# A change to a kernel

A Trainium2 kernel in Tile. Each change is traced through the code before it is run; then its result is given, and at the end why.

## The inputs

From the reference program:

~~~python
D_MODEL = 1024
BATCH = 1
SEQ = 256
DEPTH = 1
D_MIX = D_MODEL
D_CONV = D_MIX // 2
CONV_GROUPS = 8
D_GLA = D_MIX - D_CONV
GLA_HEADS = 4
HEAD_V = D_GLA // GLA_HEADS
HEAD_K = HEAD_V // 2
D_GLA_K = GLA_HEADS * HEAD_K
GATE_RANK = 16
GATE_NORMALIZER = 16.0
CHUNK = 64
D_FF = 2816
CONV_WIDTH = 3
EPS = 1e-6
SPLIT_SIZES = (D_CONV, D_CONV, D_CONV,
               D_GLA_K, D_GLA_K, D_GLA, D_GLA,
               GATE_RANK, GATE_RANK)
D_IN = sum(SPLIT_SIZES)
QBLK = 128
P_DIM = 256
MLA_HEADS = 8
Q_LORA = 256
KV_LORA = 128
NOPE_D = 64
ROPE_D = 32
V_D = 64
ROPE_THETA = 10000.0
ML_HEADS = 4
ML_HD = 128
ML_W = ML_HEADS * ML_HD
CONV_K = 4
MIX_W = MLA_HEADS * V_D + ML_W
IN_W = Q_LORA + KV_LORA + ROPE_D + ML_W + ML_W + ML_HEADS + ML_HEADS
N_GROUPS = 4
EXPERTS_PER_GROUP = 8
N_EXPERTS = N_GROUPS * EXPERTS_PER_GROUP
TOP_K = 2
D_EXPERT = 256
MOE_BLK = 128
_drawn_inputs = setup_inputs
def setup_inputs(seed=0):
    out = dict(first_inputs(seed))
    for name, value in second_inputs(seed + 1).items():
        if name != "x":
            out[name + "_2"] = value
    return out
def setup_inputs(seed=0):
    import zlib
    import numpy as np
    out = dict(_drawn_inputs(seed))
    spreads = {}
    factors = {'gate_bias_fwd': 2.871,
     'gate_bias_bwd': 2.804,
     'q_norm_g_2': 8.0,
     'kv_norm_g_2': 7.984,
     'conv_b_2': 3.882,
     'b_igate_2': 64.0,
     'mh_norm_g_2': 13.791,
     'ml_skip_2': 24.863,
     'b_router_group_2': 64.0,
     'b_router_expert_2': 42.057,
     'norm_ple_g_2': 64.0,
     'norm_ffn_g_2': 6.189}
    for name, (base, spread) in spreads.items():
        noise = np.random.default_rng([zlib.crc32(name.encode()), seed]).standard_normal(out[name].shape)
        drawn = base * np.exp(spread * noise) if base else spread * noise
        out[name] = jnp.asarray(drawn.astype(out[name].dtype))
    for name, factor in factors.items():
        out[name] = (out[name] * factor).astype(out[name].dtype)
    return out
~~~

## The kernel

This version passes the check below. Parts that the changes do not touch are left out, as marked.

~~~python
import collections
import itertools
import math
from contextlib import ExitStack
import numpy as np
import concourse.bass as bass
import concourse.tile as tile
from concourse import mybir
FT = mybir.dt.float32
FR = mybir.dt.float32r
BF = mybir.dt.bfloat16
I32 = mybir.dt.int32
U32 = mybir.dt.uint32
AF = mybir.ActivationFunctionType
OP = mybir.AluOpType
AX = mybir.AxisListType
PSUM = bass.MemoryType.PSUM
T = 256
D = 1024
KT = 8
FF = 22
EPS = 1e-6
QUADS = (0, 4, 6, 8, 10, 12, 14)
IN_QUADS = ((0, 4), (8, 24))
BUSY = 3
# ... lines 26 to 32 stand in the diff
    for name, n in (("g_mix", 8), ("g_ffn", 8), ("conv_a", 12),
                    ("gate_bias", 4), ("head_norm", 1), ("g_mix2", 8), ("g_q", 2),
                    ("g_kv", 1), ("conv_w", 16), ("conv_b", 4), ("mh_norm", 4), ("ml_skip", 4),
                    ("g_moe", 8), ("g_ple", 8), ("gate_if", 2), ("rope", 4)):
        COLS[name] = (at, n)
        at += n
    return at
NCOL = _col_layout()
WARM = 10
class Act:
# ... lines 43 to 60 left out
    def activation(self, out, in_, func, **kw):
# ... lines 62 to 65 left out
        if name:
            if self.load is not None:
                self.order(i.ins, self.load)
            self.users.append(i.ins)
        return i
class Kern:
    def __init__(self, ctx, tc, I, out):
        self.ctx, self.tc, self.I, self.out = ctx, tc, I, out
        self.keep = None
        self.nc = tc.nc
        self.V, self.A, self.PE, self.SP, self.G = self.nc.vector, Act(tc), self.nc.tensor, self.nc.sync, self.nc.gpsimd
    def col(self, name, i=0, rows=slice(None)):
        at, n = COLS[name]
        return self.cols[rows, at + i:at + i + 1]
    def split(self, hl, src, scale=None, eng=None):
        h, l = hl if isinstance(hl, tuple) else (hl[:, 0], hl[:, 1])
        if scale is None:
            a = self.A.activation(h, src, AF.Copy)
            v = (eng or self.V).tensor_tensor(l, src, h.bitcast(FT), op=OP.subtract)
        else:
            a = self.A.activation(h, src, AF.Copy, scale=scale)
            v = self.V.scalar_tensor_tensor(l, src, scale, h.bitcast(FT), op0=OP.mult, op1=OP.subtract)
        return a, v
    def two(self, name, shape):
        return [self.lp.tile(shape, FR, name=name, tag=f"hlA{i}") for i in range(2)]
# ... lines 91 to 94 left out
    def mm(self, ps, lhsT, rhs, first=True, last=True):
        return self.kept(self.PE.matmul(ps, lhsT, rhs, start=first, stop=last, skip_group_check=True))
    def warm(self, n, ps=None):
        ps = ps or self.bank()
        for _ in range(n):
            self.mm(ps, self.onb, self.onb[:, None].to_broadcast([128, 4, 128]))
        return ps
    def kept(self, i):
# ... lines 103 to 112 left out
    def bank(self, name="mm"):
        return self.pp.tile([128, 512], FT, name=name, tag="mm", bufs=4)
    def stream_init(self, raw, hl):
        self.raw_bufs, self.hl_bufs = raw, hl
        self.pages, self.where = [], []
        self.n_load = self.n_prep = self.n_take = 0
        self.raw_t, self.hl_t, self.raw_loads = {}, {}, []
        for _ in range(3):
            self.G.memset(self.wring.tile([128, 2, 1024], FR, name="hl", tag="hl", bufs=hl)[0:1, 0, 0:1].bitcast(FT), 0.0)
    def stream_add(self, dram, n_units):
        for u in range(n_units):
            if u % 2 == 0:
                self.pages.append((dram[u // 2], min(2, n_units - u)))
            self.where.append((len(self.pages) - 1, u % 2))
    def _load(self):
        j = self.n_load
        if j < len(self.pages):
            src, n = self.pages[j]
            t = self.raws.tile([128, 2048], FT, name="raw", tag="raw", bufs=self.raw_bufs)
            if j:
                self.raw_loads.append(self.SP.dma_start(t[:, 0:n * 1024], src[:, 0:n * 1024]))
# ... lines 134 to 137 left out
    def _prep(self, eng=None):
# ... lines 139 to 142 left out
        if u < self.n_first and u % 5 == 4:
            hl = self.b1.tile([128, 2, 1024], FR, name="hx", tag="hx")
        else:
            hl = self.wring.tile([128, 2, 1024], FR, name="hl", tag="hl", bufs=self.hl_bufs)
        for a in (0, 512) if u == 0 else (0,):
            b = 512 if u == 0 else 1024
            self.prepared = self.split(hl[:, :, a:a + b], self.raw_t[pg][:, i * 1024 + a:i * 1024 + a + b], eng=eng)
        self.hl_t[u] = hl
        self.n_prep += 1
        if i == self.pages[pg][1] - 1:
            del self.raw_t[pg]
            while self.n_load < min(len(self.pages), pg + 1 + self.raw_bufs):
                self._load()
    def take(self):
# ... lines 157 to 160 left out
        return self.hl_t.pop(u)
    def pump(self, after=(), most=4, eng=None, ahead=None):
        ahead = ahead or (4 if self.n_take < self.n_first - 5 else 3)
        for _ in range(min(most, self.n_take + ahead - self.n_prep, len(self.where) - self.n_prep)):
            self._prep(eng)
            self.keep_after(self.prepared, after)
# ... lines 167 to 169 left out
    def strips(self, extra=None, bank=None):
        bank = bank or self.bank
        ps = [bank(), bank()]
        for j in range(4):
            w = self.take().rearrange("p a (k n) -> p a k n", k=2)
            for k in range(2):
# ... lines 176 to 181 left out
                for i, (wh, x) in enumerate(passes):
                    for s in range(4):
                        self.last_mm = self.mm(ps[s // 2][:, (s % 2) * T:(s % 2 + 1) * T],
                                               w[:, wh, k, s * 128:(s + 1) * 128], x[:, kt],
                                               kt + i == 0 and s % 2 == 0, kt + i == KT + 1)
# ... lines 187 to 197 left out
    def run(self):
        tc, ctx = self.tc, self.ctx
        self.const = ctx.enter_context(tc.tile_pool(name="const", bufs=1))
        self.pp = ctx.enter_context(tc.tile_pool(name="psum", bufs=1, space=PSUM))
# ... lines 202 to 211 left out
        self.lp = ctx.enter_context(tc.tile_pool(name="long", bufs=1, reuse_waits="tile"))
# ... lines 213 to 215 left out
        with tc.tile_pool(name="b1", bufs=1) as self.b1:
# ... lines 217 to 221 left out
    def consts(self, done):
        V, G, c = self.V, self.G, self.const
# ... lines 224 to 226 left out
        G.iota(jp, pattern=[[1, 128]], base=0, channel_multiplier=-1)
        self.ident = c.tile([128, 128], FT, name="ident")
        v(V.tensor_scalar(self.ident, jp, 0, None, op0=OP.is_equal))
        self.ident1 = self.bm.tile([128, 128], FT, name="ident1")
        v(V.tensor_scalar(self.ident1, self.ident, 1.0, None, op0=OP.add))
        self.upper = self.bm.tile([128, 128], I32, name="upper")
        v(V.tensor_scalar(self.upper, jp, 0, None, op0=OP.is_gt))
        self.upb = c.tile([128, 128], BF, name="upb")
        v(V.tensor_scalar(self.upb, jp, 0, None, op0=OP.is_gt))
        G.memset(self.onesh, 1.0 / 128)
    def mixer(self, bm_cm):
        V, A, G, PE, SP = self.V, self.A, self.G, self.PE, self.SP
        I, b1, c, bm = self.I, self.b1, self.const, self.bm
        mm, mm3, col = self.mm, self.mm3, self.col
# ... lines 241 to 268 left out
        xHL = self.two("xHL", [128, KT, T])
# ... lines 270 to 272 left out
        for kt in range(KT):
# ... lines 274 to 280 left out
        for kt in range(0, KT, 2):
# ... lines 282 to 302 left out
        V.scalar_tensor_tensor(q, pq, 0.125, rb_b2, op0=OP.mult, op1=OP.mult)
        V.tensor_tensor(k, pk, rb_b2, op=OP.mult)
        self.consts(V.tensor_tensor(rb2, rb, rb, op=OP.mult))
# ... lines 306 to 364 left out
        ps = [[self.acc() for r in range(2)] for d in range(2)]
        at = bm.tile([128, 2, 2, 2, 128], FT, name="at")
# ... lines 367 to 416 left out
        V.tensor_tensor(gcr, pc, rb2_b2, op=OP.mult)
        V.tensor_tensor(u0, pv_, gcr, op=OP.mult)
# ... lines 419 to 445 left out
        V.tensor_tensor(gcr, pc, rb2_b2, op=OP.mult)
        pv_, pb = self.strips()
        V.tensor_tensor(u1, pv_, gcr, op=OP.mult)
# ... lines 449 to 453 left out
        for n, kt in enumerate(order[:6]):
            self.rows_product(acc, [self.take()], [yHL[kt // 4][:, :, kt % 4]], n == 0, False)
            self.pump()
        hls = [self.take(), self.take()]
        self.pump(most=1)
        self.rows_product(acc, hls, [yHL[kt // 4][:, :, kt % 4] for kt in order[6:]], False, True)
        xHL = self.two("xHL2", [128, KT, T])
# ... lines 461 to 467 left out
    def boundary(self, acc, g_row, g_next, xHL, fill):
        V, A, b1, col, x = self.V, self.A, self.b1, self.col, self.x
        y = b1.tile([128, 4, 512], FT, name="y", tag="w8")
        ss = b1.tile([128, 4], FT, name="ss", tag="ss")
        r = b1.tile([128, 2], FT, name="rp", tag="rp", bufs=2)
        before = {}
        def seq(eng, i):
            if eng in before:
                A.order(i.ins, before[eng].ins)
            before[eng] = i
            return i
        half = [slice(0, 512), slice(512, 1024)]
        def factor(t):
            for n in range(2):
                i = 2 * t + n
                seq("A", A.activation(y[:, i], acc[t][n], AF.Square, accum_out=ss[:, i:i + 1]))
            s, rt = ss[:, 2 * t:2 * t + 1], r[:, t:t + 1]
            seq("V", V.tensor_tensor(s, s, ss[:, 2 * t + 1:2 * t + 2], op=OP.add))
            seq("A", A.activation(rt, s, AF.Ln, bias=self.epsc[:, 0:1], scale=1.0 / D))
            seq("A", A.activation(rt, rt, AF.Exp, scale=-0.5))
        def added(t, n):
            i = 2 * t + n
            seq("V", V.scalar_tensor_tensor(y[:, i], acc[t][n], r[:, t:t + 1], g_row[:, half[n]], op0=OP.mult, op1=OP.mult))
            seq("V", V.tensor_tensor(x[:, t, half[n]], y[:, i], x[:, t, half[n]], op=OP.add))
        banks = {}
        def transposed(t, kts):
            for kt in kts:
                if kt // 2 not in banks:
                    banks[kt // 2] = self.acc("xt")
                at = (kt % 2) * T + t * 128
                self.PE.transpose(banks[kt // 2][:, at:at + 128], x[:, t, kt * 128:(kt + 1) * 128], self.ident)
        def of(kt):
            return banks[kt // 2][:, (kt % 2) * T:(kt % 2 + 1) * T]
        def high(kt):
            return seq("A", A.activation(xHL[0][:, kt], of(kt), AF.Copy, scale=col(g_next, kt)))
        def low(kt):
            return seq("V", V.scalar_tensor_tensor(xHL[1][:, kt], of(kt), col(g_next, kt), xHL[0][:, kt].bitcast(FT),
                                                   op0=OP.mult, op1=OP.subtract))
# ... lines 506 to 516 left out
        for kt in range(4):
            high(kt)
        seq("A", next(fill))
        for kt in range(4):
# ... lines 521 to 523 left out
        for kt in range(4, KT):
# ... lines 525 to 540 left out
        ps = self.bank()
        before = self.last_mm
# ... lines 543 to 554 left out
    def feed_forward(self):
        V, A, b1, tc = self.V, self.A, self.b1, self.tc
# ... lines 557 to 566 left out
        for n in range(NG + 1):
# ... lines 568 to 589 left out
            if n:
                a = aHL.pop(n - 1)
                if n == NG:
                    hls = [self.take(), self.take()]
# ... lines 594 to 606 left out
        xHL = self.two("x2HL", [128, KT, T])
# ... lines 608 to 612 left out
    def consts2(self, ff, done):
        V, A, G, SP, c, b2c, I, col = self.V, self.A, self.G, self.SP, self.const, self.b2c, self.I, self.col
# ... lines 615 to 622 left out
        at = COLS["g_moe"][0]
# ... lines 624 to 627 left out
        cs = self.cs = b2c.tile([128, T], FT, name="cs")
# ... lines 629 to 634 left out
        V.tensor_scalar(kk[r], kk[r], 12582912.0, None, op0=OP.add)
# ... lines 636 to 676 left out
    def block2(self):
        tc = self.tc
        V, A, G, PE, SP = self.V, self.A, self.G, self.PE, self.SP
        mm, mm3, col = self.mm, self.mm3, self.col
# ... lines 681 to 686 left out
        r3, cs = self.r3, self.cs
# ... lines 688 to 706 left out
        V.tensor_tensor(fz[g], pmi[g, 0], r3[g], op=OP.mult)
# ... lines 708 to 716 left out
        def compressed():
            pss = self.bank()
# ... lines 719 to 745 left out
        for b, ps in enumerate(self.strips(lambda kt: compressed() if kt == 4 else None, bank=self.acc)):
# ... lines 747 to 755 left out
        for b, ps in enumerate(pz):
# ... lines 757 to 855 left out
        def ml_scores(h):
# ... lines 857 to 862 left out
            if not ams:
                late.append(b2.tile([128, 4, 384], FT, name="late", tag="qT"))
# ... lines 865 to 931 left out
        list(ml_out(0))
# ... lines 933 to 940 left out
        hls = []
        def part(t, n, kts, c0=0, c1=512):
            ts, ns = slice(t * 128, (t + 1) * 128), slice(n * 512 + c0, n * 512 + c1)
            for kt in kts:
                mm3(acc[t][n][:, c0:c1], yH[:, kt, ts], yL[:, kt, ts], hls[kt][:, 0, ns], hls[kt][:, 1, ns], kt == 0,
                    kt == KT - 1)
        for kt in range(4):
            hls.append(self.take())
            for t in range(2):
                for n in range(2):
                    part(t, n, (kt,))
# ... lines 952 to 967 left out
        hls += [self.take() for _ in range(4)]
# ... lines 969 to 972 left out
        for kts in ((4, 5), (6, 7)):
            for n in range(2):
                part(0, n, kts)
# ... lines 976 to 979 left out
        part(1, 0, (4,))
        part(1, 1, (4,))
        part(1, 0, (5, 6))
        for n in range(2):
            self.x3_columns(0, n)
        part(1, 0, (7,))
        self.x3_rows(1, 0)
        self.x3_squares(1, 0, self.x3T[:, 1])
        part(1, 1, (5,))
        self.x3_logits(0, range(KT))
        self.x3_columns(1, 0)
        part(1, 1, (6, 7))
        pts = [self.bank(), self.bank()]
        seq = self.seq
# ... lines 994 to 997 left out
        for k in (0, 2):
            seq(V, self.x3_rows(1, 1, k * 128, k * 128 + 256))
            seq(A, A.activation(self.x3T[:, 0, k:k + 2].rearrange("p k m -> p (k m)"), self.x3[:, 1, 512 + k * 128:768 + k * 128],
                                AF.Square, accum_out=self.ss[:, 3 + k // 2:4 + k // 2]))
# ... lines 1002 to 1004 left out
        seq(V, V.tensor_tensor(self.ss[:, 3:4], self.ss[:, 3:4], self.ss[:, 4:5], op=OP.add))
# ... lines 1006 to 1008 left out
        self.x3_logits(1, range(4, KT))
# ... lines 1010 to 1012 left out
    def seq(self, e, i, n=None):
        for j in [i] if n is None else itertools.islice(i, n):
            if e in self.seqs:
                self.A.order(j.ins, self.seqs[e].ins)
            self.seqs[e] = j
    def x3_init(self, ps):
        self.x3_ps = ps
        self.x3 = self.x
        self.x3T = self.raws.tile([128, 2, KT, 128], FT, name="x3T", tag="raw", bufs=self.raw_bufs)
        self.ss = self.lp.tile([128, 5], FT, name="ss")
# ... lines 1023 to 1026 left out
        self.A.order(self.G.iota(p, pattern=[[0, 1]], base=0, channel_multiplier=1,
                                 allow_small_or_imprecise_dtypes=True).ins, self.summed.ins)
        self.V.tensor_scalar(q, p, 32.0, None, op0=OP.is_ge)
        for edge in (64.0, 96.0):
            self.V.scalar_tensor_tensor(q, p, edge, q, op0=OP.is_ge, op1=OP.add)
        self.V.scalar_tensor_tensor(q, q, 224.0, p, op0=OP.mult, op1=OP.add)
        self.V.tensor_scalar(r, p, 64.0, 192.0, op0=OP.is_ge, op1=OP.mult)
        self.V.tensor_tensor(r, r, p, op=OP.add)
        self.own = {True: q, False: r}
        self.pw = self.lp.tile([128, 32], FT, name="pw")
        for e in range(8):
            self.A.order(self.G.memset(self.pw[:, e::8], 0.5 ** e).ins, self.folded.ins)
    def x3_rows(self, t, n, c0=0, c1=512):
        at = self.x3[:, t, n * 512 + c0:n * 512 + c1]
        return self.V.tensor_tensor(at, self.x3_ps[t][n][:, c0:c1], at, op=OP.add)
    def x3_squares(self, t, n, junk):
        return self.A.activation(junk[:, 4 * n:4 * n + 4].rearrange("p k m -> p (k m)"),
                                 self.x3[:, t, n * 512:(n + 1) * 512], AF.Square, accum_out=self.ss[:, 2 * t + n:2 * t + n + 1])
    def x3_factor(self, t):
        s1, r = self.ss[:, 2 * t:2 * t + 1], self.r4[:, t:t + 1]
        i = [self.V.tensor_tensor(s1, s1, self.ss[:, 2 * t + 1:2 * t + 2], op=OP.add),
             self.A.activation(r, s1, AF.Ln, bias=self.epsc[:, 0:1], scale=1.0 / D),
# ... lines 1049 to 1052 left out
    def x3_columns(self, t, n, k0=0, k1=4, pt=None, vector=False):
        pt = pt or self.bank()
        for k in range(k0, k1):
            kt = 4 * n + k
            self.kept(self.PE.transpose(pt[:, k * 128:(k + 1) * 128], self.x3[:, t, kt * 128:(kt + 1) * 128], self.ident))
        dst, src = self.x3T[:, t, 4 * n + k0:4 * n + k1], pt[:, k0 * 128:k1 * 128].rearrange("p (k m) -> p k m", k=k1 - k0)
        return self.V.tensor_copy(dst, src) if vector else self.A.activation(dst, src, AF.Copy)
    def x3_logits(self, t, kts):
        if t not in self.logits:
            self.logits[t] = self.bank()
        for kt in kts:
            self.mm(self.logits[t][:, 0:36], self.x3T[:, t, kt], self.wr[:, kt], kt == 0, kt == KT - 1)
    slots = [15, 16, "hlB1", "hlB0", 9, 0, "raw", 1, 2, 4, 5, 6, 12, 11, 3, 7, 8, 10, "raw", 13, 14, "hlA0", "hlA1", 17, "raw"]
    NS = len(slots)
    def page_init(self):
        self.n_page, self.last_page = 0, None
        self.done, self.tiles = set(), {}
        self.ring_at = collections.deque((j, None) for j in self.slots)
        self.pHL = self.lp.tile([128, 2, 2, T], FR, name="pHL", tag="hlB1")
        self.keep_after(self.embedding(self.pHL, self.pl[:, 1, 512:].rearrange("p (k t) -> p k t", k=2)), self.mark)
        self.todo, down = [], []
        for g in UNITS:
            up = [k for j in range(4) for k in self.places(g, j)]
            self.todo += down + up if g == AFTER else up + down
            if g == LATE[0]:
# ... lines 1078 to 1084 stand in the diff
        return [(g, j), (g + 1, j)] if g in QUADS else [(g, j)]
    def page(self, src, dt=FT, key=None):
        j, _ = self.ring_at.popleft()
        self.n_page += 1
        if key is None or key[0] != "kept":
            self.ring_at.append((j, key))
        else:
            assert j != "raw"
        if j == "raw":
            t = self.raws.tile([128, 2048], dt, name="px", tag=j, bufs=self.raw_bufs)
        elif j in ("hlA0", "hlA1", "hlB0", "hlB1"):
            t = self.lp.tile([128, 2048], dt, name="pb", tag=j)
        else:
            t = self.first.pop(j, None) or self.rings[j].tile([128, 2048], dt, name="pg", tag=f"pg{j}")
        if src is not None:
            shape = {"q": 2} if len(src.shape) == 3 else {}
            i = self.SP.dma_start(t.rearrange("p (q n) -> p q n", **shape) if shape else t, src)
            if self.last_page is not None:
                self.A.order(i.ins, self.last_page.ins)
            self.last_page = i
        return t
    def load_pages(self, n=None):
        while self.todo and (self.n_page < n if n else self.ring_at[0][1] is None or self.ring_at[0][1] in self.done):
            g, j = k = self.todo.pop(0)
            I = self.I
            if g == "kept":
                self.tiles[k] = self.page(None, FR if j else FT, k)
                continue
            if g == "wpg":
                src = I["wpg"][j]
# ... lines 1115 to 1120 left out
            self.tiles[k] = self.page(src, key=k)
            self.epages[k] = self.tiles[k].rearrange("p (e k n) -> p e k n", **({"e": 2, "k": 2} if j < 5 else {"e": 4, "k": 2}))
    def used(self, g, parts):
        self.done.update(k for j in parts for k in self.places(g, j))
    def rsqrt_col(self, pool, out, x, n, eng=None):
        V = self.V
        yi = pool.tile([128, n], I32, name="rs_i", tag="rs_i", bufs=2)
        t = pool.tile([128, n], FT, name="rs_t", tag="rs_t", bufs=2)
        V.tensor_scalar(yi, x.bitcast(I32), 1, None, op0=OP.logical_shift_right)
        V.tensor_scalar(yi, yi, -1, 0x5f3759df, op0=OP.mult, op1=OP.add)
        y = yi.bitcast(FT)
        for i in range(3):
            if eng is not None:
                eng.tensor_tensor(t, y, y, op=OP.mult)
                eng.tensor_tensor(t, t, x, op=OP.mult)
                eng.tensor_scalar(t, t, -0.5, 1.5, op0=OP.mult, op1=OP.add)
                eng.tensor_tensor(out, t, y, op=OP.mult)
                y = out
                continue
            V.tensor_tensor(t, y, y, op=OP.mult)
            V.scalar_tensor_tensor(t, t, -0.5, x, op0=OP.mult, op1=OP.mult)
            V.scalar_tensor_tensor(out, t, 1.5, y, op0=OP.add, op1=OP.mult)
            y = out
    def moe(self):
        tc, lp = self.tc, self.lp
        V, A, G, PE, I = self.V, self.A, self.G, self.PE, self.I
        mm, col, seq = self.mm, self.col, self.seq
# ... lines 1148 to 1151 left out
        mp = self.mp = ctx.enter_context(tc.tile_pool(name="moe", bufs=1, side="right", reuse_waits="tile"))
        pages, load_pages = self.epages, self.load_pages
        load_pages(self.NS)
        def places(tile, g, base=0):
            n = 32 if g in QUADS else 64
            G.iota(tile.rearrange("p (e r) -> p e r", r=n), pattern=[[256, 128 // n], [1, n]], base=base,
                   channel_multiplier=0, allow_small_or_imprecise_dtypes=True)
            return tile
        scr = mp.tile([128, 452], FT, name="scr", tag="y")
        ic0 = places(scr[:, 308:436], UNITS[0], 512 * UNITS[0])
        ie = scr[0:1, 436:452].bitcast(BF)
        G.iota(ie, pattern=[[256, 32]], base=0, channel_multiplier=0, allow_small_or_imprecise_dtypes=True)
# ... lines 1164 to 1167 left out
        cw = mp.tile([128, 5, 2], FT, name="cw")
# ... lines 1169 to 1193 left out
        def gathered(i, pin=lambda e, j: None):
            xg = xgs[i] = mp.tile([128, KT, 128], FT, name="xg", tag="xg")
            for kt in range(KT):
                ps = gps[i, kt // 4][:, kt % 4 * 128:(kt % 4 + 1) * 128]
                if kt % 2:
                    pin(V, V.tensor_scalar(xg[:, kt], ps, col("g_moe", kt), None, op0=OP.mult))
                else:
                    pin(A, A.activation(xg[:, kt], ps, AF.Copy, scale=col("g_moe", kt)))
# ... lines 1202 to 1204 left out
        for _ in range(4):
# ... lines 1206 to 1217 left out
        counts = mp.tile([1, 34], I32, name="counts")
# ... lines 1219 to 1238 left out
        def codes_of(i):
            g = UNITS[i]
            if ics[0] != (g in QUADS):
                ics[:] = g in QUADS, places(lp.tile([128, 128], FT, name="ic", tag="route"), g)
            cu = mp.tile([128, 2, 2], FT, name="cu", tag="cu", bufs=2)
            V.tensor_scalar(cu, cw[:, 0:2], -512.0 * g, None, op0=OP.add)
            return ics[1], cu
        def places_of(i):
            ic, cu = codes_of(i)
            gh = ghs[i] = self.const.tile([128, 2, 128], FT, name="gh", tag="ones")
            for t in range(2):
                list(one_hot(ic, gh, t, cu[:, 0, t:t + 1], cu[:, 1, t:t + 1]))
# ... lines 1251 to 1257 left out
        def place_weights(i, ps):
            for t in range(2):
                mm(ps, ghs[i][:, t], cw[:, :, t], t == 0, t == 1)
            own = mp.tile([128, 8], FT, name="own", tag="own")
            V.tensor_scalar(own[:, 4:5], self.own[UNITS[i] in QUADS], 512.0 * UNITS[i], None, op0=OP.add)
            V.tensor_copy(own[:, 0:4], ps[:, 0:4])
            wts[i] = mp.tile([128, 2], FT, name="wt", tag="wt", bufs=2)
# ... lines 1265 to 1268 left out
        def tokens_of(i, to=None):
            gh = places_of(i)
            ps = self.bank()
            for t in range(2):
                self.kept(PE.transpose(ps[:, t * 128:(t + 1) * 128], gh[:, t], self.ident))
            gts[UNITS[i]] = mp.tile([128, T], FR, name="gt", tag="gt") if to is None else to
            A.activation(gts[UNITS[i]], ps[:, 0:T], AF.Copy)
# ... lines 1276 to 1279 left out
        def up(g, between=None):
            xg = xgs[UNITS.index(g)]
            ps = self.bank()
            for kt in range(KT):
                for es, pg, e in experts(g):
                    mm(ps[es], xg[:, kt, es], pages[pg, kt // 2][:, e, kt % 2], kt == 0, kt == KT - 1)
# ... lines 1286 to 1289 left out
        def glu(i, ps, a=None):
# ... lines 1291 to 1294 left out
        def act_t(a, ps, at=None):
            for f in range(2):
                self.kept(PE.transpose(ps[:, f * 128:(f + 1) * 128], a[:, f * 128:(f + 1) * 128], self.ident))
# ... lines 1298 to 1302 left out
        def down(g, at, n, busy=0):
            ps = yps[g, n] = self.bank()
            if busy:
                self.warm(busy, ps)
            if n == 0:
                for f in range(2):
                    for es, pg, e in experts(g):
                        mm(ps[es], at[:, f, es], pages[pg, 4][:, e, f], f == 0, f == 1)
                return self.used(g, (4,))
            for q in (0, 1) if n == 1 else (n - 2,):
                cs = slice(q * 256, q * 256 + 256) if n == 1 else slice(0, 256)
                for f in range(2):
                    for i, (es, pg, e) in enumerate(experts(g)):
                        w = pages[g + q, 5][:, i, f] if g in QUADS else pages[g, 5][:, 2 * q + e, f]
                        mm(ps[es, cs], at[:, f, es], w, f == 0 and (q == 0 or n > 1), f == 1)
            if n == 1 and g != SPARE:
                self.used(g, (5,))
            if n > 1:
                self.done.add((g + n - 2, 5))
        span = (0, 512), (512, 1024), (512, 768), (768, 1024)
        def rows(g, n, y=None):
            ys[g, n] = mp.tile([128, 2, 512], FR, name="y", tag="y") if y is None else y
            c0, c1 = span[n]
            i = self.split(ys[g, n], yps.pop((g, n))[:, 0:c1 - c0])
# ... lines 1327 to 1329 left out
        def scatter(g, n):
            gt, y = gts[g], ys.pop((g, n))
            c0, c1 = span[n]
            ps = [acc[t][c0 // 512][:, c0 % 512:c0 % 512 + c1 - c0] for t in range(2)]
            for t in range(2):
                for j in range(2):
                    mm(ps[t], gt[:, t * 128:(t + 1) * 128], y[:, j], j == 0 and g == UNITS[0], j == 1 and g == UNITS[-1])
        last = {}
        pu = up(UNITS[0], lambda: place_weights(0, self.bank()[:, 0:5]))
        ats = {}
        def kept(g, j):
            if g in LATE:
                return self.tiles["kept", j][:, LATE.index(g) * T:LATE.index(g) * T + T]
        for i, g in enumerate(UNITS[:-1]):
            prev, after = UNITS[i - 1] if i else None, UNITS[i + 1]
# ... lines 1345 to 1347 left out
            pending = prev is not None and g != AFTER and prev not in LATE
# ... lines 1349 to 1351 left out
            if pending:
                scatter(prev, 1)
            if prev in LATE:
                scatter(prev, 0)
            ps = self.bank()
            place_weights(i + 1, ps[:, 256:261])
            at = ats[g] = act_t(a, ps, kept(g, 0))
            if g != SPARE:
                pu = up(after)
            tokens_of(i, kept(g, 1))
            if after == UNITS[-1]:
                break
            down(g, at, 0)
            rows(g, 0)
            if g not in LATE:
                down(g, at, 1)
                scatter(g, 0)
            self.keep = None
            if g == SPARE:
                rows(g, 1)
                scatter(g, 1)
                load_pages()
                self.overflow(acc, cw, counts)
                self.used(g, (4, 5))
                pu = up(after)
            load_pages()
# ... lines 1378 to 1390 stand in the diff
            yield
            yield rows(g, n, yq[:, m % 2])
# ... lines 1393 to 1399 stand in the diff
        V, pw = self.V, self.pw
        lg, gl, eq, lm, other, rt, s = (scr[:, a:b] for a, b in ((0, 32), (32, 36), (36, 68), (68, 100), (164, 168),
                                                                 (168, 178), (178, 179)))
        oh = scr[:, 100:164].rearrange("p (n e) -> p n e", n=2)
        self.routed[t] = oh, rt
        yield V.scalar_tensor_tensor(scr[:, 0:36], self.logits[t][:, 0:36], self.r4[:, t:t + 1], self.br, op0=OP.mult,
                                     op1=OP.add)
# ... lines 1407 to 1429 left out
    def more_places(self, first, n_experts, rank, n, chunks, acc, cw, counts):
        V, A, G, PE, I, mp = self.V, self.A, self.G, self.PE, self.I, self.mp
        mm, col = self.mm, self.col
        pg = [self.tiles[k] for j in (4, 5) for k in self.places(SPARE, j)]
        NS = n * chunks
        ids = pg[3][:, 1536:1536 + NS]
        G.iota(ids, pattern=[[1, NS]], base=first * 256 + rank, channel_multiplier=0, allow_small_or_imprecise_dtypes=True)
        with self.tc.For_i(first // 2, (first + n_experts) // 2, 1) as pair:
            for half in range(2):
                count = self.nc.values_load(counts[:, bass.ds(pair * 2 + half, 1)], min_val=0, max_val=T)
                with self.tc.If(count > rank):
                    for j in range(5):
                        G.dma_start(pg[j // 2][:, (j % 2) * 1024:(j % 2 + 1) * 1024],
                                    I["we"][bass.ds(pair * 5 + j, 1), :, half * 1024:(half + 1) * 1024]
                                    .rearrange("o p n -> p (o n)"))
                    for q in range(2):
                        G.dma_start(pg[2][:, 1024:2048].rearrange("p (f q c) -> p q f c", f=2, q=2)[:, q],
                                    I["wq"][q, :, bass.ds(pair * 1024 + half * 512, 512)]
                                    .rearrange("p (f c) -> p f c", f=2))
                    gh = mp.tile([128, 2, NS], FT, name="gho", tag="y")
# ... lines 1450 to 1454 left out
                    xg = pg[3][:, 0:KT * NS].rearrange("p (k s) -> p k s", k=KT)
                    for kt in range(KT):
# ... lines 1457 to 1460 left out
                        V.tensor_scalar(xg[:, kt], ps[:, 0:NS], col("g_moe", kt), None, op0=OP.mult)
                    for q in range(chunks):
                        ps = self.bank()
                        for kt in range(KT):
                            w = pg[kt // 4].rearrange("p (k n) -> p k n", k=4)
                            mm(ps[0:n], xg[:, kt, q * n:(q + 1) * n], w[:, kt % 4], kt == 0, kt == KT - 1)
                        gt = mp.tile([128, T], FT, name="gto", tag="gt")
                        for t in range(2):
                            w = mp.tile([128, 2, n], FT, name="wo", tag="y")
# ... lines 1470 to 1484 left out
                        y = mp.tile([128, D], FT, name="yo", tag="y")
# ... lines 1486 to 1496 left out
    def tail(self, acc, part):
        mp = self.mp
        V, A, G, PE, SP, I = self.V, self.A, self.G, self.PE, self.SP, self.I
        last = self.last
        def seq(e, i):
            A.order(i.ins, last[e].ins)
            last[e] = i
            return i
        def split(hl, src, scale=None):
            for e, i in zip("AV", self.split(hl, src, scale)):
# ... lines 1507 to 1520 stand in the diff
            for e, i in zip("AV", self.split(hls[kt], wpg[kt // 2][:, (kt % 2) * 1024:(kt % 2 + 1) * 1024],
                                             self.col("g_ple", kt))):
                yield seq(e, i)
        def summed(t, cs):
            seq("V", V.tensor_tensor(x4[:, t, cs], acc[t][cs.start // 512][:, cs.start % 512:cs.start % 512 + cs.stop - cs.start],
                                     x4[:, t, cs], op=OP.add))
        def transposed(t, cs):
            ps = self.bank()
            n = cs.stop - cs.start
            for k in range(n // 128):
                at = cs.start + k * 128
                self.kept(PE.transpose(ps[:, k * 128:(k + 1) * 128], x4[:, t, at:at + 128], self.ident))
            return xHL[t][:, :, cs], ps[:, 0:n]
        def squares(t, i, cs):
            n = cs.stop - cs.start
            seq("A", A.activation(tmp[:, t, 0:n], x4[:, t, cs], AF.Square, accum_out=ss[:, 3 * t + i:3 * t + i + 1]))
        def product(ps, t, ns, kt):
            ks = slice(kt * 128, (kt + 1) * 128)
            self.mm3(ps, xHL[t][:, 0, ks], xHL[t][:, 1, ks], hls[kt][:, 0, ns], hls[kt][:, 1, ns], kt == 0, kt == KT - 1)
        pss = {}
        def products(kt, t):
            for n in range(2):
# ... lines 1543 to 1549 stand in the diff
            for e, i in zip("AV", next(p)):
                seq(e, i)
# ... lines 1552 to 1632 stand in the diff
            seq("A", A.activation(ths[i], ps, AF.Tanh, scale=r5[:, t:t + 1]))
        def piece(i):
            t, cs = cuts[i]
            seq("V", V.scalar_tensor_tensor(ths[i], ths[i], 1.0, self.pl[:, t, cs], op0=OP.add, op1=OP.mult))
            seq("V", V.tensor_tensor(x4[:, t, cs], x4[:, t, cs], ths[i], op=OP.add))
        def square(i):
            t, cs = cuts[i]
            seq("A", A.activation(ths[i], x4[:, t, cs], AF.Square, accum_out=s6[:, i:i + 1]))
        def factor(t, s):
            A.activation(r6[:, t:t + 1], s, AF.Ln, bias=b6[:, t:t + 1], scale=1.0 / D)
            seq("A", A.activation(r6[:, t:t + 1], r6[:, t:t + 1], AF.Exp, scale=-0.5))
# ... lines 1644 to 1678 stand in the diff
def _unit(a):
    return np.ascontiguousarray(a).reshape(128, 1024)
def _pages(units):
    assert len(units) % 2 == 0
    u = np.stack(units).reshape(len(units) // 2, 2, 128, 1024).transpose(0, 2, 1, 3)
    return np.ascontiguousarray(u).reshape(len(units) // 2, 128, 2048)
def layout(x):
# ... lines 1686 to 1688 left out
    A["x"] = np.ascontiguousarray(g["x"][0].reshape(2, 128, D).transpose(1, 0, 2))
# ... lines 1690 to 1693 left out
        at, n = COLS[name]
# ... lines 1695 to 1711 left out
    at = COLS["gate_if"][0]
    cols[32:36, at] = g["b_igate_2"][0]
    cols[32:36, at + 1] = g["b_fgate_2"][0]
    at = COLS["rope"][0]
# ... lines 1716 to 1731 left out
    def four(w, starts):
        c4 = _strip(w, np.concatenate([ar(at, at + 128) for at in starts]))
        units.extend(_unit(c4[:, 2 * j:2 * j + 2]) for j in range(4))
# ... lines 1735 to 1741 left out
    for kt in (0, 1, 4, 5, 6, 7, 2, 3):
        units.append(_unit(w_out[kt * 128:(kt + 1) * 128]))
    w_ple = g["w_ple_2"][0].reshape(2, 128, 2, 512).transpose(2, 1, 0, 3)
    units.append(_unit(w_ple[0]))
    w_up, w_down = g["w_up"][0], g["w_down"][0]
    NG = FF // 2
    for n in range(NG + 1):
        for m in {NG - 2: (NG - 2, NG - 1), NG - 1: (), NG: ()}.get(n, (n,)):
            four(w_up, [(h * FF + 2 * m + i) * 128 for h in range(2) for i in range(2)])
        if n:
            for kt in (2 * n - 2, 2 * n - 1):
                units.append(_unit(w_down[kt * 128:(kt + 1) * 128]))
    units.append(_unit(w_ple[1]))
# ... lines 1755 to 1768 left out
    units.append(_unit(np.concatenate([w[:, :, :64].reshape(128, 512), w[:, :, 64:].reshape(128, 512)], 1)))
    w = g["w_uq_2"][0].reshape(2, 128, 8, 96).transpose(1, 2, 0, 3)
    w = np.concatenate([w, w[..., 64 + sw]], -1)
    for h in range(2):
        units.append(_unit(w[:, 4 * h:4 * h + 4]))
    units.append(np.zeros((128, 1024), f))
# ... lines 1775 to 1788 left out
    A["wpg"] = _pages([_unit(w[kt * 128:(kt + 1) * 128]) for kt in range(8)])
    A["g_final"] = np.ascontiguousarray(g["final_norm_g_2"])
    return A
def kernel(**inputs):
# ... lines 1793 to 1798 left out
    out = nc.dram_tensor("out", (128, 2, D), FT, kind="ExternalOutput").ap()
# ... lines 1800 to 1804 left out
    return np.ascontiguousarray(got.transpose(1, 0, 2)).reshape(1, T, D)
~~~

## The check

Each version is built for the chip and then run in the instruction-level simulator with its race detector on. The run must end, and the outputs must be finite and agree with the reference within bounds. A version can fail by a data race, a semaphore race, a deadlock, NaN or inf, wrong values, a read of memory that it has not written, or a refusal by the build. The simulator fills memory that was never written with NaN and refuses most reads of bytes that still belong to an earlier tile. Tile gives a tile its slot at its first write; tiles of one tag take their slots in the order in which the code first writes them, while other ready work may be reordered; a deadlock over slots is found when the kernel is built.

## Change 1, to the kernel above

~~~diff
--- before.py
+++ after.py
@@ -26,7 +26,7 @@
 UNITS = (4, 6, 2, 3, 0, 8, 10, 12, 14)
 SPARE = 6
 AFTER = UNITS[UNITS.index(SPARE) + 1]
-LATE = UNITS[-4:]
+LATE = UNITS[-5:]
 COLS = {}
 def _col_layout():
     at = 0
@@ -1078,7 +1078,7 @@
                 self.todo[-3:-3] = [("kept", 0), ("kept", 1)]
             down = [k for j in ((4,) if g in LATE else (4, 5)) for k in self.places(g, j)]
         third, fourth = [[(g + q, 5) for g in LATE] for q in range(2)]
-        self.todo += down + [("wpg", 0)] + third + [("wpg", 1), ("wpg", 2)] + fourth + [("wpg", 3)]
+        self.todo += (down + third[:2] + [("wpg", 0), third[2], ("wpg", 1), ("wpg", 2)] + third[3:] + fourth + [("wpg", 3)])
         self.epages = {}
     @staticmethod
     def places(g, j):
@@ -1378,13 +1378,13 @@
         ats[after] = act_t(glu(i + 1, pu), self.bank(), kept(after, 0))
         tokens_of(i + 1, kept(after, 1))
         load_pages()
+        yq = mp.tile([128, 2, 2, 256], FR, name="yq", tag="xg")
         down(g, at, 0)
         rows(g, 0)
         scatter(g, 0)
         down(after, ats[after], 0, BUSY)
         rows(after, 0)
         load_pages()
-        yq = self.tiles["kept", 1][:, 1024:].rearrange("p (m a n) -> p m a n", m=2, a=2)
         def part(n, m):
             g = LATE[m]
             down(g, ats[g], n)
@@ -1393,7 +1393,7 @@
             scatter(g, n)
             yield
         self.warm(BUSY)
-        scatter(after, 0)
+        self.scatter_last = lambda: scatter(after, 0)
         self.last = last
         self.tail(acc, part)
     def route(self, t, scr):
@@ -1507,14 +1507,14 @@
                 seq(e, i)
         wpg = [self.tiles["wpg", j] for j in range(4)]
         half = [slice(0, 512), slice(512, 1024)]
-        hls = [self.page(None, FR).rearrange("p (a n) -> p a n", a=2) for _ in range(KT - 1)]
-        xHL = [self.page(None, FR).rearrange("p (a n) -> p a n", a=2) for _ in range(2)]
-        hls.append(self.page(None, FR).rearrange("p (a n) -> p a n", a=2))
+        pages = [self.page(None, FR).rearrange("p (a n) -> p a n", a=2) for _ in range(KT + 2)]
+        hls, xHL = pages[:2] + pages[4:], pages[2:4]
         self.pl = self.page(self.pl_dram).rearrange("p (t n) -> p t n", t=2)
-        gf = mp.tile([128, D], FT, name="gf", tag="xg")
+        gf = self.page(None)[:, 0:D]
         SP.dma_start(gf, self.bcast_rows(I["g_final"], D))
         x4 = self.x3
         ss = mp.tile([128, 6], FT, name="ss5")
+        pre = mp.tile([128, 2], FT, name="pre")
         r5 = mp.tile([128, 2], FT, name="r5")
         tmp = mp.tile([128, 2, 512], FT, name="tmp", tag="y")
         def weight(kt):
@@ -1543,7 +1543,7 @@
                 if (t, n) not in pss:
                     pss[t, n] = self.acc() if t == 0 else self.bank()
                 product(pss[t, n], t, half[n], kt)
-        third, fourth = [[part(n, m) for m in range(4)] for n in (2, 3)]
+        third, fourth = [[part(n, m) for m in range(5)] for n in (2, 3)]
         c3, c4 = slice(512, 768), slice(768, 1024)
         def down(p):
             next(p)
@@ -1552,81 +1552,89 @@
         scatter = next
         w = [weight(kt) for kt in range(KT)]
         high = low = next
-        high(w[0])
+        down(third[0])
+        self.scatter_last()
+        down(third[1])
         summed(0, half[0])
         summed(1, half[0])
-        low(w[0])
-        down(third[0])
         x = [transposed(t, half[0]) for t in range(2)]
+        scatter(third[0])
+        scatter(third[1])
         for t in range(2):
             split(*x[t])
-        down(third[1])
-        scatter(third[0])
+        list(w[0])
+        down(third[2])
+        products(0, 0)
         list(w[1])
-        products(0, 0)
-        scatter(third[1])
-        down(third[2])
-        squares(0, 0, half[0])
         products(0, 1)
+        scatter(third[2])
+        for t in range(2):
+            squares(t, 0, half[0])
+        products(1, 0)
+        list(w[2])
+        products(1, 1)
+        list(w[3])
         down(third[3])
-        scatter(third[2])
-        squares(1, 0, half[0])
-        products(1, 0)
+        products(2, 0)
+        down(third[4])
+        list(w[4])
         scatter(third[3])
-        list(w[2])
-        high(w[3])
+        products(2, 1)
+        scatter(third[4])
+        down(fourth[0])
         summed(0, c3)
         summed(1, c3)
-        low(w[3])
-        products(1, 1)
+        products(3, 0)
+        down(fourth[1])
+        list(w[5])
         x = [transposed(t, c3) for t in range(2)]
+        scatter(fourth[0])
+        down(fourth[2])
         for t in range(2):
             split(*x[t])
-        products(2, 0)
-        products(2, 1)
         for t in range(2):
             squares(t, 1, c3)
-        down(fourth[0])
-        list(w[4])
-        products(3, 0)
-        down(fourth[1])
-        scatter(fourth[0])
-        list(w[5])
-        down(fourth[2])
         products(3, 1)
+        down(fourth[3])
+        s1 = ss.rearrange("p (t n) -> p t n", t=2)
+        seq("V", V.tensor_tensor(pre, s1[:, :, 0], s1[:, :, 1], op=OP.add))
+        seq("V", V.tensor_scalar(pre, pre, 4.0 / D, 4 * EPS, op0=OP.mult, op1=OP.add))
         scatter(fourth[1])
         scatter(fourth[2])
+        down(fourth[4])
         products(4, 0)
-        down(fourth[3])
-        products(4, 1)
-        s1 = ss.rearrange("p (t n) -> p t n", t=2)
-        seq("V", V.tensor_tensor(s1[:, :, 0], s1[:, :, 0], s1[:, :, 1], op=OP.add))
         scatter(fourth[3])
-        list(w[6])
+        scatter(fourth[4])
+        high(w[6])
         high(w[7])
+        low(w[6])
         summed(0, c4)
         summed(1, c4)
-        low(w[7])
         for t in range(2):
             squares(t, 2, c4)
+        low(w[7])
+        products(4, 1)
+        x = [transposed(t, c4) for t in range(2)]
+        split(*x[0])
+        seq("V", V.scalar_tensor_tensor(pre, s1[:, :, 2], 4.0 / D, pre, op0=OP.mult, op1=OP.add))
+        split(*x[1])
+        self.rsqrt_col(mp, r5, pre, 2)
         products(5, 0)
-        x = [transposed(t, c4) for t in range(2)]
-        products(5, 1)
-        for t in range(2):
-            split(*x[t])
-        seq("V", V.tensor_tensor(s1[:, :, 0], s1[:, :, 0], s1[:, :, 2], op=OP.add))
-        V.tensor_scalar(s1[:, :, 0], s1[:, :, 0], 4.0 / D, 4 * EPS, op0=OP.mult, op1=OP.add)
-        self.rsqrt_col(mp, r5, s1[:, :, 0], 2)
+        for n in range(2):
+            for kt in (6, 7):
+                product(pss[0, n], 0, half[n], kt)
+        for kt in (5, 6, 7):
+            product(pss[1, 0], 1, half[0], kt)
+        product(pss[1, 1], 1, half[1], 5)
         out = self.page(None).rearrange("p (t n) -> p t n", t=2)
         s6 = mp.tile([128, 4], FT, name="s6")
         b6 = mp.tile([128, 2], FT, name="b6")
         r6 = mp.tile([128, 2], FT, name="r6")
         cuts = [(0, half[0]), (0, half[1]), (1, half[0]), (1, c3), (1, c4)]
         ths = [tmp[:, 0], tmp[:, 1], tmp[:, 0], tmp[:, 1, 0:256], tmp[:, 1, 256:512]]
-        for t, cs in cuts:
+        for cs in (c3, c4):
             for kt in (6, 7):
-                ps = pss[t, cs.start // 512][:, cs.start % 512:cs.start % 512 + cs.stop - cs.start]
-                product(ps, t, cs, kt)
+                product(pss[1, 1][:, cs.start - 512:cs.stop - 512], 1, cs, kt)
         def tanh(i):
             t, cs = cuts[i]
             ps = pss[t, cs.start // 512][:, cs.start % 512:cs.start % 512 + cs.stop - cs.start]
@@ -1644,35 +1652,36 @@
         def scaled(n):
             seq("A", A.activation(out[:, 0, half[n]], out[:, 0, half[n]], AF.Copy, scale=r6[:, 0:1]))
             SP.dma_start(self.out[:, 0, half[n]], out[:, 0, half[n]])
+        def gain(t, n):
+            seq("V", V.tensor_tensor(out[:, t, half[n]], x4[:, t, half[n]], gf[:, half[n]], op=OP.mult))
         tanh(0)
+        tanh(1)
         piece(0)
-        tanh(1)
+        square(0)
         piece(1)
-        square(0)
-        G.tensor_tensor(out[:, 0, half[0]], x4[:, 0, half[0]], gf[:, half[0]], op=OP.mult)
         tanh(2)
+        G.tensor_scalar(b6[:, 0:1], s6[:, 0:1], 1.0 / D, EPS, op0=OP.mult, op1=OP.add)
+        square(1)
+        gain(0, 0)
+        gain(0, 1)
         piece(2)
-        square(1)
-        G.tensor_scalar(b6[:, 0:1], s6[:, 0:1], 1.0 / D, EPS, op0=OP.mult, op1=OP.add)
-        G.tensor_tensor(out[:, 0, half[1]], x4[:, 0, half[1]], gf[:, half[1]], op=OP.mult)
         tanh(3)
+        gain(1, 0)
         piece(3)
         tanh(4)
-        piece(4)
         square(2)
         G.tensor_scalar(b6[:, 1:2], s6[:, 2:3], 1.0 / D, EPS, op0=OP.mult, op1=OP.add)
+        piece(4)
         factor(0, s6[:, 1:2])
         seq("V", V.scalar_tensor_tensor(tmp[:, 1], x4[:, 1, half[1]], 1.0, x4[:, 1, half[1]], op0=OP.mult, op1=OP.mult,
                                         accum_out=s6[:, 3:4]))
+        factor(1, s6[:, 3:4])
+        gain(1, 1)
         scaled(0)
         for n in range(2):
-            seq("V", V.tensor_tensor(out[:, 1, half[n]], x4[:, 1, half[n]], gf[:, half[n]], op=OP.mult))
-        factor(1, s6[:, 3:4])
-        seq("V", V.tensor_scalar(out[:, 1, half[0]], out[:, 1, half[0]], r6[:, 1:2], None, op0=OP.mult))
-        SP.dma_start(self.out[:, 1, half[0]], out[:, 1, half[0]])
+            seq("V", V.tensor_scalar(out[:, 1, half[n]], out[:, 1, half[n]], r6[:, 1:2], None, op0=OP.mult))
+            SP.dma_start(self.out[:, 1, half[n]], out[:, 1, half[n]])
         scaled(1)
-        seq("V", V.tensor_scalar(out[:, 1, half[1]], out[:, 1, half[1]], r6[:, 1:2], None, op0=OP.mult))
-        SP.dma_start(self.out[:, 1, half[1]], out[:, 1, half[1]])
 def _strip(w, cols):
     k = w.shape[0] // 128
     return w[:, cols].reshape(k, 128, -1).transpose(1, 0, 2)
~~~

### Trace

1. The diff, hunk by hunk.
 - `LATE`: four units become five, `(0, 8, 10, 12, 14)`.
 - `page_init`: the third-quarter pages are interleaved with `wpg` pages in `todo`.
 - `moe`: `yq` moves from the upper half of the kept page 1 to an `mp` tile with tag "xg", shape [128, 2, 2, 256]. `scatter(after, 0)` is deferred into a lambda.
 - `tail` set-up: ten pages are sliced into `hls` and `xHL`, `gf` becomes a page, and `pre` is new.
 - `third`, `fourth`: five generators each.
 - The schedule of `down`, `scatter`, `products`, `transposed` and `split` is rewritten. It touches "mm" PSUM banks, acc banks and `yq` slots.
 - The ending: `gain` runs on VectorE, and tanh, square and factor are reordered.

2. Kept pages. `kept` slices `LATE.index(g) * T` with T=256, so index 4 covers columns 1024 to 1280 of a 2048-wide page. The old `yq` began at column 1024, so moving it was necessary. Where do the kept pages land in the ring?
 - The `todo` entries before unit 0 are 8 (unit 4), 12 (unit 6), 4+4 (unit 2) and 4+2 (unit 3), 34 in all.
 - Unit 0 adds 8+2, making 44. The insertion at `[-3:-3]` puts the kept pages at indices 41 and 42.
 - Of 25 slots, 41-25=16 and 42-25=17 give `slots` entries 8 and 10. Neither is "raw", so `assert j != "raw"` holds.

3. The "xg" tag. The tile `xg` is [128, 8, 128] and the new `yq` is 2·2·256, so each holds 1024 four-byte elements and the space is equal. The last gather is for unit 14, and `up(after)` reads it before `act_t(glu(i + 1, pu), ...)`. The first `yq` write comes in `rows(g, n, yq[:, m % 2])`, after that. `gf` no longer uses the tag. This closes.

4. Tail pages against the ring. Counting on: 46 with the kept pages, then 10 for each of units 8, 10, 12 and 14 (86), 2 for the final down, and 14 for thirds, fourths and `wpg`, making 102.
 - With 23 rotating slots, the ten pages replace entries 79 to 88. Entry 88 is the third[0] page, and it holds `hls[7]`.
 - `down(third[0])` precedes `w[7]`, so that slot is free in time.
 - `gf` takes entry 90, `wpg` 0, which `w[0]` and `w[1]` read early. `out` takes entry 91, the page of third[2].
 - No printed line makes these circular.

5. The deferred scatter. `self.scatter_last()` runs after `down(third[0])` and before `summed(0, half[0])`. It writes `acc[t][0]`, and the closing flag `g == UNITS[-1]` belongs to it. `summed` reads after it, so this is sound.

6. `yq` slots. The tail's `down(p)` does `next(p)` twice, so it runs both the product and `rows(g, n, yq[:, m % 2])`, and the third `next` scatters.
 - Thirds: m=0 and m=1 fill slots 0 and 1, and both are scattered before m=2 reuses slot 0. m=2 is scattered before m=4, and m=1 before m=3. Clean.
 - Fourths: `down(fourth[0])` takes slot 0, `down(fourth[1])` slot 1, `scatter(fourth[0])` frees slot 0, and `down(fourth[2])` takes slot 0. Next comes `down(fourth[3])`, slot 1, and only later `scatter(fourth[1])`.
 - So unit 12's rows overwrite unit 8's in `yq[:, 1]` before `scatter(fourth[1])` reads them. In program order the read sees the later write, so Tile's own ordering gives unit 8's tokens unit 12's rows in columns 768 to 1023. The old order had `scatter(fourth[1])` before `down(fourth[3])`.
 - This is a fault of values, if the build is reached.

7. "mm" banks. `bank()` is `tag="mm", bufs=4`. Do more than four ever have to live at once?
 - `products(0, 1)` means kt=0, t=1. It takes `pss[1, 0]` and `pss[1, 1]` with `self.bank()`. Both live until `tanh(2)` to `tanh(4)`, at the end. Two slots remain.
 - Half 0 transposes: two banks, before any `pss[1, n]`, and `split` follows without a `down` between. Closes.
 - Thirds: `down(third[2])`, `[3]` and `[4]` each take one bank, and `rows` reads it at once. Closes.
 - Middle: after `down(fourth[1])` and `list(w[5])` comes `x = [transposed(t, c3) for t in range(2)]`. Each call takes `ps = self.bank()` and its PE transposes write it. Held now: `pss[1,0]`, `pss[1,1]`, x[0], x[1], which is four of four.
 - The next line, `scatter(fourth[0])`, writes `acc` and takes no bank.
 - Then `down(fourth[2])` reaches `ps = yps[g, n] = self.bank()`, a fifth tile, and its first matmul needs a slot.
 - `for t in range(2): split(*x[t])`, which would end x[0] and x[1], stands after it.

8. Could the scheduler pull the split forward and free a slot? First writes of one tag keep code order, so x[0] and x[1] hold their slots before the fifth tile. The splits run on ScalarE and VectorE.
 - `down` in `tail` runs `for e, i in zip("AV", next(p)): seq(e, i)`, so the rows of fourth[2] enter the chains "A" and "V".
 - `split` in `tail` does `seq(e, i)` too, and `seq` calls `A.order(i.ins, last[e].ins)`.
 - So the activation of split x[0] is ordered after the activation of rows(fourth[2]), and likewise on V. The body of `order` is left out; its use everywhere is as an edge from one instruction to an earlier one.
 - The circle: rows(fourth[2]) needs its matmul; the matmul needs an "mm" slot; the slot needs split x[0] or x[1] finished, or the `tanh` reads; split x comes after rows(fourth[2]) in the chain, and `tanh` comes after both in the same "A" chain.
 - No other holder can let go: the bank of `down(fourth[1])` is already counted as returned.

9. Does the old order show the same pattern? There, `transposed(t, c3)` was followed directly by `split(*x[t])`, and `down(fourth[0])` came afterwards, so at most four lived. At c4 the new code calls `transposed` after all downs, with no `bank()` between it and both splits. Only the c3 place holds five.

10. The ending. `gain(0, 0)` and the others read x4 after `piece` on the V chain, and read `gf`, filled by its DMA. `b6[:, 0:1]` is written by GpSimd from `s6` before `factor(0, ...)`. SBUF operands only, so GpSimd can reach them. `pre` gets its first write from `ss` columns 0 and 1, after both `squares`, and `rsqrt_col` reads it after the column 2 addition. These hold.

11. Ranking. The five-bank circle of steps 7 and 8 does not depend on timing and would be found when slots are assigned at the build. The overwritten `yq` slot of step 6 would give wrong values, but only in a run that the build does not reach. The forecast is a deadlock over "mm" slots at `down(fourth[2])`, with wrong values the fallback if the chain edges were looser than they read.

Verdict before the run: it deadlocks (chance of passing: 3 in 100).

### Result

The version deadlocked.

~~~text
DeadlockException: Deadlock detected!
Tile mm_6688 (needed by I-6689, InstMatmult from kernel.py::96) is waiting for a slot of tag 'mm' (without tag= or offset=, a tile's tag is its name) of pool 'psum' (bufs=4); all of that tag's slots are held by mm_6572, mm_6576, mm_6678, mm_6681.
If the tiles on a line above must be live at the same time, raise bufs= for their tag or give some of them another tag.
  line 1809, in kernel: with tile.TileContext(nc) as tc:
~~~

## Trying a fix

Steps 7 and 8 found it: I-6689 is the first matmul of `down(fourth[2])`, for mm_6688; mm_6572 and mm_6576 are `pss[1, 0]` and `pss[1, 1]`, mm_6678 and mm_6681 the c3 transposes. Splits must come first; step 6's `scatter(fourth[1])` must precede `down(fourth[3])`.

~~~diff
--- before.py
+++ after.py
@@ -1590,15 +1590,15 @@
         x = [transposed(t, c3) for t in range(2)]
         scatter(fourth[0])
-        down(fourth[2])
         for t in range(2):
             split(*x[t])
+        down(fourth[2])
         for t in range(2):
             squares(t, 1, c3)
         products(3, 1)
+        scatter(fourth[1])
         down(fourth[3])
         s1 = ss.rearrange("p (t n) -> p t n", t=2)
         seq("V", V.tensor_tensor(pre, s1[:, :, 0], s1[:, :, 1], op=OP.add))
         seq("V", V.tensor_scalar(pre, pre, 4.0 / D, 4 * EPS, op0=OP.mult, op1=OP.add))
-        scatter(fourth[1])
         scatter(fourth[2])
         down(fourth[4])
~~~

Both c3 splits now stand before `down(fourth[2])` in the chains, so two "mm" slots come free for its tile and at most four are live. Each half of `yq` is scattered before its next rows. No tile is added. The remaining risk is a fault in the tail pages or the ending that the deadlock hid; the ring count, with `hls[0]` and `pl` both on "raw", shows no circle, so a pass is likely. Chance of passing: 85 in 100.

The patched version passed the check.

The run confirms that the patched order builds and gives right values; it was not run on a chip. The patch cures the deadlock, giving up `down(fourth[2])` ahead of the c3 splits. "Splits must come first" is too strong: one finished split frees a slot, so by the code placing `down(fourth[2])` between the two splits would also free one; that order was not run. No run tested the move of `scatter(fourth[1])` alone.

## Why change 1 failed

The first rule below decides the deadlock; the second guards the values and was not reached by the failing build. Both are read from the code. A tile of tag "mm" needs one of four slots, `bufs=4`, so while all four are held, at least one must be drained by instructions that are not chained behind the product that wants a fifth. A half of `yq`, picked by `m % 2`, has to be scattered before its next `rows`. Before the change, the c3 splits directly followed their transposes, and `scatter(fourth[1])` preceded `down(fourth[3])`.

On a chip. The build stops while the instructions are being ordered, so no program exists and nothing reaches a chip.

The trace in hindsight. Steps 7 and 8 decided it, and both hold.

Step 8 rested on the left-out body of `order`; the result fits its reading but prints no edge. Step 6's second fault was not run by itself, since the build stopped first. The patched version does not have it: `scatter(fourth[1])` now precedes `down(fourth[3])`.

To carry over. When a hand-chained schedule moves a bank-taking product between a transpose and the split that drains it, count the live tiles of that tag at the new place, and if no slot is left, check whether the chain holds the draining of every one of those tiles behind the new product.
